# A change to a kernel

A Trainium2 kernel in raw Bass. Each change is traced through the code before it is run; then its result is given, and at the end why.

## The inputs

From the reference program:

~~~python
D_MODEL = 1024
BATCH = 1
SEQ = 1024
DEPTH = 1
CHUNK = 64
Q_BLOCK = 128
EPS = 1e-6
NEG_INF = -1e30
MLA_HEADS = 4
MLA_NOPE = 128
MLA_ROPE = 64
MLA_V = 128
Q_LORA = 256
KV_LORA = 128
ROPE_THETA = 10000.0
RWKV_HEADS = 8
RWKV_HD = 64
RWKV_W = RWKV_HEADS * RWKV_HD
DECAY_LORA = 64
AAA_LORA = 64
GATE_LORA = 128
LNX_EPS = 64e-5
MLA_OUT = MLA_HEADS * MLA_V
MIX_W = MLA_OUT + RWKV_W
MLA_IN = Q_LORA + KV_LORA + MLA_ROPE
RWKV_IN = 3 * RWKV_W + DECAY_LORA + AAA_LORA + GATE_LORA
IN_COLS = MLA_IN + RWKV_IN
MEM_TOKENS = 256
XA_HEADS = 4
XA_HD = D_MODEL // XA_HEADS
PEER_HEADS = 8
N_KEYS = 128
N_EXPERTS = N_KEYS * N_KEYS
PEER_TOPK = 16
PEER_QDIM = 256
PEER_HALF = PEER_QDIM // 2
TOKEN_BLOCK = 128
kernel_name = "hybrid_mla_rwkv7_peer_block"
~~~

The reference program's inputs, by name, type and shape:

~~~text
x: float32 [1, 1024, 1024]
mem: float32 [1, 256, 1024]
positions: int32 [1, 1024]
norm_mix_g: float32 [1, 1024]
w_in: float32 [1, 1024, 2240]
shift_mu: float32 [1, 1792]
q_norm_g: float32 [1, 256]
kv_norm_g: float32 [1, 128]
w_uq: float32 [1, 256, 768]
w_ukv: float32 [1, 128, 1024]
rw_w0: float32 [1, 512]
rw_w_up: float32 [1, 64, 512]
rw_a0: float32 [1, 512]
rw_a_up: float32 [1, 64, 512]
rw_g_up: float32 [1, 128, 512]
rw_k_k: float32 [1, 512]
rw_k_a: float32 [1, 512]
rw_r_k: float32 [1, 8, 64]
rw_lnx_w: float32 [1, 512]
rw_lnx_b: float32 [1, 512]
w_out: float32 [1, 1024, 1024]
norm_xa_g: float32 [1, 1024]
norm_mem_g: float32 [1, 1024]
xa_wq: float32 [1, 1024, 1024]
xa_wk: float32 [1, 1024, 1024]
xa_wv: float32 [1, 1024, 1024]
xa_wo: float32 [1, 1024, 1024]
norm_ffn_g: float32 [1, 1024]
peer_wq: float32 [1, 1024, 2048]
peer_keys: float32 [1, 8, 2, 128, 128]
expert_u: float32 [1, 16384, 1024]
expert_v: float32 [1, 16384, 1024]
final_norm_g: float32 [1024]
~~~

## The kernel

This version passes the check below. Parts that the changes do not touch are left out, as marked.

~~~python
from contextlib import ExitStack
import concourse.bass as bass
import numpy as np
from concourse import mybir
F32 = mybir.dt.float32
F32R = mybir.dt.float32r
I32 = mybir.dt.int32
U32 = mybir.dt.uint32
ALU = mybir.AluOpType
ACT = mybir.ActivationFunctionType
AX = mybir.AxisListType
P = 128
D = 1024
T = 1024
# ... lines 15 to 19 left out
ROPE = 64
# ... lines 21 to 23 left out
PAIRS = 4
CH = 64
# ... lines 26 to 40 left out
class Stage:
# ... lines 42 to 45 left out
    def __exit__(self, *e):
        done = self.stack.__exit__(*e)
# ... lines 48 to 51 left out
    def sb(self, name, shape, dt=F32):
        return self.stack.enter_context(self.nc.sbuf_tensor(f"{self.name}_{name}", shape, dt))
    def psum(self, name, shape, dt=F32):
        return self.stack.enter_context(self.nc.psum_tensor(f"{self.name}_{name}", shape, dt))
    def sem(self, name):
        self.sems.append(self.nc.alloc_semaphore(f"{self.name}_{name}"))
        return self.sems[-1]
    def block(self):
        return self.stack.enter_context(self.nc.Block())
def col(consts, name, i=0, rows=P):
# ... lines 62 to 66 left out
def build_constants(nc, consts, cols_d):
    with Stage(nc, "const") as st:
        loaded, made = st.sem("loaded"), st.sem("made")
# ... lines 70 to 75 left out
        def _(pool):
            nc.gpsimd.memset(consts["ones"][:, :], 1.0)
            nc.gpsimd.memset(consts["eps"][:, 0:1], EPS)
            nc.gpsimd.memset(consts["eps"][:, 1:2], LNX_EPS).then_inc(made, 1)
            nc.gpsimd.memset(consts["ident"][:, :], 0.0).then_inc(made, 1)
            pool.wait_ge(made, 2)
            nc.gpsimd.affine_select(out=consts["ident"][:, :], in_=consts["ident"][:, :], compare_op=ALU.not_equal,
                                    fill=1.0, base=0, pattern=[[-1, P]], channel_multiplier=1).then_inc(made, 1)
            bd = consts["headones"]
            nc.gpsimd.memset(bd[:, :], 1.0).then_inc(made, 1)
            pool.wait_ge(made, 4)
            nc.gpsimd.memset(bd[0:64, 64:128], 0.0).then_inc(made, 1)
            nc.gpsimd.memset(bd[64:128, 0:64], 0.0).then_inc(made, 1)
            rot = consts["rot"]
            nc.gpsimd.memset(rot[:, :], 0.0).then_inc(made, 1)
            pool.wait_ge(made, 7)
            nc.gpsimd.affine_select(out=rot[:, 0:32], in_=rot[:, 0:32], compare_op=ALU.not_equal, fill=-1.0,
# ... lines 93 to 111 stand in the diff
                nc.gpsimd.memset(m4[0:64, i, 64:128], 0.0).then_inc(made, 1)
                n += 1
            nc.gpsimd.affine_select(out=low[:, :], in_=low[:, :], compare_op=ALU.is_ge, fill=0.0, base=-1,
                                    pattern=[[-1, P]], channel_multiplier=1).then_inc(made, 1)
            n += 1
            pool.wait_ge(made, n)
            nc.gpsimd.memset(low[64:128, 0:64], 0.0).then_inc(made, 1)
            n += 1
            pool.wait_ge(made, n)
            for l in range(6):
                b = 1 << l
                v = lv[:, l, :].rearrange("p (j y) -> p j y", y=2 * b)
                nc.gpsimd.memset(v[:, :, b:2 * b], 0.0).then_inc(made, 1)
                n += 1
                pool.wait_ge(made, n)
                nc.gpsimd.affine_select(out=v[:, :, 0:b], in_=v[:, :, 0:b], compare_op=ALU.is_ge, fill=0.0,
                                        base=-b, pattern=[[-2 * b, P // (2 * b)], [0, b]],
                                        channel_multiplier=1).then_inc(made, 1)
                n += 1
                pool.wait_ge(made, n)
                nc.gpsimd.affine_select(out=v[:, :, 0:b], in_=v[:, :, 0:b], compare_op=ALU.is_ge, fill=0.0,
                                        base=2 * b - 1, pattern=[[2 * b, P // (2 * b)], [0, b]],
# ... lines 134 to 145 stand in the diff
    halves = [(a, min(HALF, width - a)) for a in range(0, width, HALF)]
    with Stage(nc, name) as st:
        sq = st.sb("sq", [P, 2, width])
        std = st.sb("std", [P, width])
        sums = [st.psum(f"sums{i}", [P, HALF]) for i in range(len(halves))]
# ... lines 151 to 154 left out
        def _(sp):
            if load is not None:
                for kc in range(KC):
                    sp.dma_start(src[:, kc, :], load[kc]).then_inc(loaded, 16)
        @block.scalar
        def _(act):
            for kc in range(KC):
# ... lines 162 to 165 left out
                nc.scalar.activation(sq[:, kc % 2, :], src[:, kc, :], ACT.Square).then_inc(sq_ready, 1)
# ... lines 167 to 175 left out
                    last = nc.tensor.matmul(sums[i][:, 0:w], consts["ones"][:, :], sq[:, kc % 2, a:a + w],
                                            start=(kc == 0), stop=(kc == KC - 1))
# ... lines 178 to 188 left out
class SplitInput:
    def __init__(self, nc, st, consts, src, gain=None, high=None, low=None, rstd=None):
        self.nc, self.consts, self.src, self.gain = nc, consts, src, gain
        self.high = st.sb("high", [P, KC, T], F32R) if high is None else high
        self.low = st.sb("low", [P, KC, T], F32R) if low is None else low
# ... lines 194 to 203 left out
    def part(self, kc):
        return self.scaled[:, kc % 2, :] if self.gain else self.src[:, kc, :]
    def highs(self, act, loaded=None):
        for kc in range(KC):
# ... lines 208 to 211 left out
            self.nc.scalar.activation(self.high[:, kc, :], self.part(kc), ACT.Copy).then_inc(self.high_ready, 1)
# ... lines 213 to 221 left out
    def add_squares(self, pool):
        for m in range(KC // 2):
# ... lines 224 to 226 left out
            self.nc.gpsimd.tensor_tensor(self.acc[:, m % 2, :], self.sq[:, 0, :], self.sq[:, 1, :],
                                         ALU.add).then_inc(self.sq_added, 1)
# ... lines 229 to 231 left out
            last = self.nc.tensor.matmul(self.sums[:, h, :], self.consts["ones"][:, :],
                                         self.acc[:, m % 2, h * HALF:(h + 1) * HALF],
                                         start=(m == 0), stop=(m == KC // 2 - 1))
# ... lines 235 to 257 left out
class Projection:
# ... lines 259 to 280 left out
    def high(self, act, i, k):
        act.wait_ge(self.w_ready[i], k)
        self.nc.scalar.activation(self.wh[i][:, :], self.raw[i][:, :], ACT.Copy).then_inc(self.w_high, 1)
    def low(self, dve, i, tile):
# ... lines 285 to 293 left out
    def highs(self, act, after=None):
# ... lines 295 to 300 left out
    def first_lows(self, dve, loaded=None):
        dve.nop().then_inc(self.taken, 2)
# ... lines 303 to 318 left out
    def products(self, pe, after=None):
# ... lines 320 to 347 left out
def project_in_stage(nc, consts, x_d, xT, weights, feats_d):
    with Stage(nc, "pin") as st:
# ... lines 350 to 382 left out
        def _(dve):
# ... lines 384 to 388 left out
            def take(i, tile):
                nc.vector.tensor_tensor(raw[i][:, 1:T + 1], proj.product(i), x.rstd[:, :], ALU.mult
                                        ).then_inc(proj.taken, 1)
                at = bass.ds(tile + mu0, 1) if not isinstance(tile, int) else slice(tile + mu0, tile + mu0 + 1)
# ... lines 393 to 444 left out
                nc.tensor.matmul(rot_ps[:, h, :], consts["rot"][:, :], kr[:, h * HALF:(h + 1) * HALF],
                                 start=True, stop=True).then_inc(rot_ready, 1)
# ... lines 447 to 449 left out
                    last = nc.tensor.matmul(sums[:, (f // 2) * 2 + h, :], consts["ones"][:, :],
                                            sq[:, f, h * HALF:(h + 1) * HALF], start=(f != 1), stop=(f != 0))
# ... lines 452 to 474 left out
            nc.vector.tensor_scalar(ang[:, :], ang[:, :], col(consts, "inv", 0, ROPE), None, ALU.mult)
# ... lines 476 to 491 left out
def mla_stage(nc, consts, feats, cos, sin, krope, mix, w_q, w_kv, gates_d):
# ... lines 493 to 496 left out
    before = [sum(groups[:i]) for i in range(NT + 1)]
    with Stage(nc, "mla") as st:
# ... lines 499 to 533 left out
        def _(pe):
            def scores(h, i):
                pe.wait_ge(x_taken, h * takes + (1 + (3 if i == 0 else 3 + i)))
                dst = x[(i + 1) % 2]
# ... lines 538 to 577 left out
                    last = nc.tensor.matmul(x[0][:, a, :], consts["rot"][:, :], qraw[:, a * HALF:(a + 1) * HALF],
                                            start=True, stop=True)
# ... lines 580 to 597 left out
        def _(act):
# ... lines 599 to 604 left out
            nc.scalar.activation(rsum[:, 0:1], consts["ones"][:, 0:1], ACT.Copy).then_inc(x_taken, 1)
            nc.scalar.activation(rsum[:, 1:2], consts["ones"][:, 0:1], ACT.Copy).then_inc(pt_taken, 2)
            with act.Fori(0, MLA_HEADS) as h:
                act.wait_ge(x_full, h * fills + 1)
                act.wait_ge(rope_done, h + 1)
                nc.scalar.activation(qraw[:, :], x[0][0:ROPE, :, :].rearrange("p a b -> p (a b)"),
                                     ACT.Copy).then_inc(x_taken, 1)
                act.wait_ge(x_full, h * fills + 2)
                nc.scalar.activation(qn[:, :], x[1][:, :, :].rearrange("p a b -> p (a b)"),
                                     ACT.Copy).then_inc(x_taken, 1)
                act.wait_ge(x_full, h * fills + 4)
                nc.scalar.activation(kn[:, :], x[1][:, :, :].rearrange("p a b -> p (a b)"),
                                     ACT.Copy).then_inc(x_taken, 1)
                act.wait_ge(x_full, h * fills + 5)
                act.wait_ge(po_taken, h * NT + 2)
                nc.scalar.activation(v[:, :, :].rearrange("p a b -> p (a b)"),
                                     x[0][:, :, :].rearrange("p a b -> p (a b)"), ACT.Copy).then_inc(x_taken, 1)
                exps(h, 0)
                for i in range(NT):
                    for g in range(groups[i]):
# ... lines 625 to 629 left out
                        nc.scalar.activation(prT[i % 2][:, 4 * g:4 * g + m, :], pt[n % 2][:, 0:m, :],
                                             ACT.Copy).then_inc(pt_taken, 1)
# ... lines 632 to 634 left out
        def _(dve):
# ... lines 636 to 657 left out
            with dve.Fori(0, MLA_HEADS) as h:
# ... lines 659 to 664 left out
                nc.vector.tensor_tensor(qr[:, :], qr[:, :], qrot[:, :], ALU.add).then_inc(rope_done, 1)
# ... lines 666 to 673 left out
def rwkv_stage(nc, consts, feats_d, w_up_d, a_up_d, g_up_d, mix):
    decay = float(np.exp(-0.5))
    W = PAIRS * P
    with Stage(nc, "rwkv") as st:
# ... lines 678 to 681 left out
        def tile4(name, n=1):
            return st.sb(name, [P, PAIRS * n, P])
        sgw, al, gate, cum, prev, rem = (tile4(x) for x in ("sgw", "al", "gate", "cum", "prev", "rem"))
        w_t, w_inv, w_prev, w_rem = (tile4(x) for x in ("w_t", "w_inv", "w_prev", "w_rem"))
        kkr, sqk, nrm, kap, b, ta, k2 = (tile4(x) for x in ("kkr", "sqk", "nrm", "kap", "b", "ta", "k2"))
        ktrt = st.sb("ktrt", [P, PAIRS, 2, P])
# ... lines 688 to 700 stand in the diff
        state = [tile4(f"state{c}") for c in range(2)]
        ysb, yc, sqy, std = (tile4(x) for x in ("ysb", "yc", "sqy", "std"))
        bank = [st.psum(f"bank{i}", [P, PAIRS, P]) for i in range(8)]
        rt_keep = tile4("rt_keep")
        per_tile = {}
        def sem(name, n):
            per_tile[name] = (st.sem(name), n)
            return name
        for name, n in (("loaded", 64), ("pre", 2), ("biased", 2), ("gated", 1), ("sig", 2), ("cums", 1), ("kk", 1),
# ... lines 710 to 721 stand in the diff
        def flat(x):
# ... lines 723 to 730 stand in the diff
            def wait(self, name, k):
                s, n = per_tile[name]
                self.eng.wait_ge(s, self.t * n + (self.ahead * n + k))
            def tokens(self):
                if isinstance(self.t, int):
                    return slice((self.t + self.ahead) * P, (self.t + self.ahead + 1) * P)
# ... lines 737 to 748 left out
        def _(sp):
# ... lines 750 to 756 left out
            sp.dma_start(w_up[:, :], w_up_d).then_inc(w_loaded, 16)
            sp.dma_start(a_up[:, :], a_up_d).then_inc(w_loaded, 16)
            sp.dma_start(g_up[:, :], g_up_d).then_inc(w_loaded, 16)
            load(slice(0, P), None)
            with sp.Fori(0, NT - 1) as t:
                start = sp.snap(t * P + P)
                Tile(sp, t).wait("bonus", 1)
                load(bass.ds(start, P), Tile(sp, t))
        @block.tensor
        def _(pe):
# ... lines 767 to 782 left out
                    inc(nc.tensor.matmul(flat(bank[6]), consts["headones"][:, :], flat(sqk), start=True, stop=True),
                        "norms")
            def matrices(w, before):
# ... lines 786 to 796 left out
                        last = nc.tensor.transpose(bank[6 + n % 2][:, f, :], src(f), consts["ident"][:, :])
# ... lines 798 to 800 left out
                        inc(nc.tensor.matmul(flat(bank[0]), consts["headones"][:, :], flat(ysb), start=True,
                                             stop=True), "mean")
                if before:
                    before.wait("sqy", 1)
                    inc(nc.tensor.matmul(flat(bank[1]), consts["headones"][:, :], flat(sqy), start=True, stop=True),
                        "var")
                w.wait("khbh", 1)
                for h in range(2 * PAIRS):
                    f, rows = h // 2, slice(64 * (h % 2), 64 * (h % 2) + 64)
                    if h >= 4:
# ... lines 811 to 824 stand in the diff
                    before.wait("std", 1)
                inc(nc.tensor.matmul(flat(bank[1]), consts["headones"][:, :], flat(rk), start=True, stop=True),
                    "bonus_mm")
                w.wait("masked", 8)
                for h in range(2 * PAIRS):
                    last = nc.tensor.matmul(bank[3][:, h // 2, 64 * (h % 2):64 * (h % 2) + 64], gm[:, h, 0, :],
# ... lines 831 to 849 stand in the diff
                        inc(last, "gate_mm")
# ... lines 851 to 874 stand in the diff
                    for f in range(PAIRS):
                        last = nc.tensor.matmul(bank[c][:, f, :],
                                                nu[rows, 0, 2 * f:2 * f + 2, :].rearrange("p h c -> p (h c)"),
                                                br_t[rows, f, :], start=True, stop=True)
                    inc(last, "at_mm")
                    for f in range(PAIRS):
                        nc.tensor.matmul(bank[2 + c][:, f, :], kr_t[rows, f, :], v_t[rows, f, :],
                                         start=True, stop=False)
                        last = nc.tensor.matmul(bank[2 + c][:, f, :], br_t[rows, f, :],
                                                nu[rows, 1, 2 * f:2 * f + 2, :].rearrange("p h c -> p (h c)"),
                                                start=False, stop=True)
# ... lines 886 to 898 stand in the diff
                    w.wait("state", c + 1)
                    for f in range(PAIRS):
                        last = nc.tensor.matmul(bank[5][:, f, c * CH:(c + 1) * CH], state[c][:, f, :],
                                                q1[:, f, c * CH:(c + 1) * CH], start=False, stop=(c == 1),
                                                skip_group_check=True)
                    if c == 1:
                        inc(last, "y_mm")
                    w.wait("at", c + 1)
# ... lines 907 to 912 left out
            pe.wait_ge(w_loaded, 48)
# ... lines 914 to 916 left out
            inc(nc.tensor.matmul(flat(bank[0]), consts["headones"][:, :], flat(ysb), start=True, stop=True), "mean")
            w.wait("sqy", 1)
            inc(nc.tensor.matmul(flat(bank[1]), consts["headones"][:, :], flat(sqy), start=True, stop=True), "var")
        @block.scalar
        def _(act):
            def prepare(w, step, before):
# ... lines 923 to 933 left out
                if step == 3:
# ... lines 935 to 937 left out
                    if before:
                        before.wait("diag", 2)
# ... lines 940 to 947 left out
            def norm_std(w):
                w.wait("var", 1)
                w.wait("copied", 2)
                inc(nc.scalar.activation(flat(std), flat(bank[1]), ACT.Sqrt, bias=consts["eps"][:, 1:2],
                                         scale=1.0 / CH), "std")
            def matrices(w, before):
                for n, dst in enumerate((rhsU[:, :, 0:64], kr_t, br_t, v_t)):
                    w.wait("trans", n + 1)
                    src = bank[6 + n % 2]
# ... lines 957 to 964 left out
                    norm_std(before)
                    before.wait("q1", 1)
                inc(nc.scalar.activation(rt_keep[:, :, :], ktrt[:, :, 1, :], ACT.Copy), "kept")
                w.wait("ux", 1)
                inc(nc.scalar.activation(rhsU[:, :, 64:128], flat(bank[3]).rearrange("p (h c) -> p h c", c=64),
# ... lines 970 to 980 stand in the diff
                    if l == 2:
                        prepare_next(0)
# ... lines 983 to 989 stand in the diff
                prepare_next(5)
                w.wait("y_mm", 1)
                inc(nc.scalar.activation(flat(ysb), flat(bank[5]), ACT.Copy), "y")
            each_tile(act, prepare, matrices, solve)
            norm_squares(Tile(act, NT - 1))
            norm_std(Tile(act, NT - 1))
        @block.gpsimd
        def _(pool):
# ... lines 998 to 1008 left out
            def norm(w):
# ... lines 1010 to 1014 left out
                w.wait("normed", 2)
                inc(nc.gpsimd.tensor_tensor(yc[:, :, :], yc[:, :, :], cols_over(consts, "lnb", PAIRS, P), ALU.add),
                    "normed")
                w.wait("normed", 3)
                inc(nc.gpsimd.tensor_tensor(flat(yc), flat(yc), flat(bonus_kept), ALU.add), "normed")
# ... lines 1020 to 1041 stand in the diff
                w.wait("bonus", 1)
                inc(nc.gpsimd.tensor_tensor(bonus_kept[:, :, :], bonus[:, :, :], over_heads(consts["ones"][:, :]),
                                            ALU.mult), "copied")
                w.wait("gate", 1)
                inc(nc.gpsimd.tensor_tensor(gate_kept[:, :, :], gate[:, :, :], over_heads(consts["ones"][:, :]),
# ... lines 1047 to 1056 stand in the diff
                for c in range(2):
                    end = w_t[:, :, c * CH + CH - 1:c * CH + CH].broadcast_to([P, PAIRS, P])
                    inc(nc.gpsimd.tensor_tensor(diag[c][:, :, :], over_heads(consts["ident"][:, :]), end, ALU.mult),
                        "diag")
                if before:
# ... lines 1062 to 1072 left out
        def _(dve):
# ... lines 1074 to 1110 left out
                    inc(nc.vector.tensor_tensor(ktrt[:, :, 1, :], rkv[:, 0:4, :], w_t[:, :, :], ALU.mult), "ktrt")
# ... lines 1112 to 1119 left out
            def center(w):
                w.wait("mean", 1)
                w.wait("y", 1)
                w.wait("copied", 2)
                inc(nc.vector.scalar_tensor_tensor(out=flat(yc), in0=flat(bank[0]), scalar=-1.0 / CH, in1=flat(ysb),
                                                   op0=ALU.mult, op1=ALU.add), "yc")
            def invert_std(w, half):
                w.wait("std", 1)
                part = std[:, half * 2:half * 2 + 2, :]
                inc(nc.vector.reciprocal(part, part), "rstd")
            def matrices(w, before):
                if before:
# ... lines 1132 to 1168 stand in the diff
                for c in range(2):
                    w.wait("at_mm", c + 1)
                    nc.vector.tensor_tensor(at[c][:, :, :], bank[c][:, :, :], over_heads(consts["headones"][:, :]),
                                            ALU.mult)
                    w.wait("e_mm", c + 1)
                    nc.vector.tensor_tensor(es[c][:, :, :], bank[2 + c][:, :, :], over_heads(consts["headones"][:, :]),
                                            ALU.mult)
                    dve.drain()
                    w.wait("diag", c + 1)
                    inc(nc.vector.tensor_tensor(flat(at[c]), flat(at[c]), flat(diag[c]), ALU.add), "at")
# ... lines 1179 to 1189 left out
def residual_stage(nc, consts, name, weights, acts, src, dst, load=None):
    with Stage(nc, name) as st:
# ... lines 1192 to 1196 left out
        def _(sp):
            proj.first_loads(sp)
            if load is not None:
                sp.dma_start(src[:, :, :], load.rearrange("k p t -> p k t")).then_inc(loaded, 16)
# ... lines 1201 to 1209 left out
        def _(dve):
# ... lines 1211 to 1213 left out
            def take(i, tile):
                at = bass.ds(tile, 1) if not isinstance(tile, int) else slice(tile, tile + 1)
                nc.vector.tensor_tensor(dst[:, at, :].rearrange("p a t -> p (a t)"),
                                        src[:, at, :].rearrange("p a t -> p (a t)"), proj.product(i),
                                        ALU.add).then_inc(proj.taken, 1)
            proj.takes(dve, take)
def queries_stage(nc, consts, h, weights, q):
    with Stage(nc, "xq") as st:
# ... lines 1222 to 1239 left out
        def _(dve):
            proj.first_lows(dve)
            def take(i, tile):
                at = bass.ds(tile, 1) if not isinstance(tile, int) else slice(tile, tile + 1)
# ... lines 1244 to 1246 left out
def memory_stage(nc, memn, w_k, w_v, k, v):
    hd = D // XH
    with Stage(nc, "kv") as st:
# ... lines 1250 to 1263 left out
        def _(pe):
            for h in range(XH):
                for kind in range(2):
# ... lines 1267 to 1270 left out
                    for a in range(2):
                        part = slice(a * P, (a + 1) * P)
# ... lines 1273 to 1279 left out
        def _(act):
            for h in range(XH):
                for kind, dst in enumerate((k, v)):
                    n = 2 * h + kind
                    act.wait_ge(mm_done, n + 1)
                    nc.scalar.activation(dst[:, h, :], ps[n % 4][:, :], ACT.Copy).then_inc(taken, 1)
def cross_attention_stage(nc, consts, qo, k, v):
    hd = D // XH
    scale = float(hd ** -0.5)
    with Stage(nc, "xa") as st:
# ... lines 1290 to 1301 left out
        def at(i, n=1):
# ... lines 1303 to 1308 left out
        def _(pool):
            nc.gpsimd.tensor_copy(q[:, :, :], qo[:, 0:2, :]).then_inc(q_in, 1)
            nc.gpsimd.tensor_copy(vh[:, :, :].rearrange("p m c -> p (m c)"), v[:, 0, :]).then_inc(v_in, 1)
            with pool.Fori(0, XH - 1) as h:
                pool.wait_ge(s_full, h * 2 + 2)
                nc.gpsimd.tensor_copy(q[:, :, :], qo[:, at(h * 2 + 2, 2), :]).then_inc(q_in, 1)
                pool.wait_ge(po_full, h * 4 + 4)
                nc.gpsimd.tensor_copy(vh[:, :, :].rearrange("p m c -> p (m c)"),
                                      v[:, at(h + 1), :].rearrange("p a c -> p (a c)")).then_inc(v_in, 1)
# ... lines 1318 to 1356 left out
        def _(act):
# ... lines 1358 to 1363 left out
            def transposed(h, s):
                for m in range(2):
                    act.wait_ge(pt_full, h * 4 + (2 * s + m + 1))
                    act.wait_ge(po_taken, h * 4 + (2 * s + 2))
                    nc.scalar.activation(prT[:, m, :], pt[m][:, :, :].rearrange("p a b -> p (a b)"),
                                         ACT.Copy).then_inc(pt_taken, 1)
# ... lines 1370 to 1411 left out
PASSES = ((0, 1, 2), (3, 4, 5))
# ... lines 1413 to 1420 left out
GROUP = 2
HOME_ROWS = 4
WT = 2 * PH
FIRST_UNIT = 3
# ... lines 1425 to 1428 left out
def unit_pieces():
    at, slot = {}, FIRST_UNIT
# ... lines 1431 to 1438 left out
def peer_stage(nc, consts, h, high, low, rstd, w_query, keys_d, expert_u, expert_uv, fin_row, scores_d, hidden_d, gates_d, h_d,
# ... lines 1440 to 1446 left out
    with Stage(nc, "peer") as st:
# ... lines 1448 to 1477 left out
            early_rows = low_home["rows"] + [home.enter_context(nc.sbuf_tensor(f"peer_rows{i}", [P, 2 * D], F32))
                                             for i in range(HOME_ROWS, RING_IN)]
# ... lines 1480 to 1509 left out
        done = [raw[0], raw[1], hid[0], hid[1]]
# ... lines 1511 to 1513 left out
        def pair(i):
# ... lines 1515 to 1537 left out
        def rows(p):
# ... lines 1539 to 1713 left out
                    last = nc.tensor.matmul(ps[2][:, a, :], consts["ones"][:, :],
                                            sq_sum[:, m % 2, a * HALF:(a + 1) * HALF],
                                            start=(m == 0), stop=(m == KC // 2 - 1))
# ... lines 1717 to 1811 left out
        def _(act):
# ... lines 1813 to 1844 left out
            def row_gelu(slot):
                if slot in gelu_at:
                    g = gelu_at[slot]
                    part = slice(GROUP * g, GROUP * g + GROUP)
# ... lines 1849 to 1865 left out
            def squares(p):
# ... lines 1867 to 1875 left out
                part = slice(first, first + len(PASSES[p]))
# ... lines 1877 to 1933 left out
        def _(dve):
# ... lines 1935 to 1953 left out
            def take(j):
# ... lines 1955 to 1957 left out
                nc.vector.tensor_tensor(q[j % 2][:, :], pair(j % 2), rstd[:, :], ALU.mult).then_inc(w_taken, 1)
            def choose(n, piece):
# ... lines 1960 to 2002 left out
                if piece == 5:
# ... lines 2004 to 2017 left out
                    else:
                        nc.vector.tensor_scalar(idx[:, n, :], flat_e[:, :], float(T), tok[:, tile:tile + 1], ALU.mult,
                                                ALU.add).then_inc(idx_ready, 1)
# ... lines 2021 to 2032 left out
            def row_sums(slot):
# ... lines 2034 to 2036 left out
                part = slice(GROUP * g, GROUP * g + GROUP)
# ... lines 2038 to 2040 left out
                for p in range(GROUP * g, GROUP * g + GROUP):
                    dve.drain()
                    nc.vector.scalar_tensor_tensor(out=acc[tile][:, :], in0=rows(p)[0][:, D:2 * D],
                                                   scalar=pre[:, p:p + 1], in1=acc[tile][:, :], op0=ALU.mult,
                                                   op1=ALU.add).then_inc(row_used, 1)
# ... lines 2046 to 2061 left out
            def others(p):
                for i in range(len(PASSES[p])):
# ... lines 2064 to 2066 left out
                    nc.vector.tensor_copy(done[i][:, HALF:D], ps[(p * len(PASSES[0]) + i) % 4][:, 1, :]).then_inc(other_out, 1)
            def normalize(p):
                first = p * len(PASSES[0])
                part = std[:, first:first + len(PASSES[p])]
                dve.wait_ge(rooted, p + 1)
                nc.vector.reciprocal(part, part).then_inc(inverted, 1)
# ... lines 2073 to 2091 left out
            nc.vector.tensor_copy(identr[:, :], consts["ident"][:, :])
# ... lines 2093 to 2142 left out
def build(nc, a, out):
    with ExitStack() as ctx:
        def sb(name, shape, dt=F32):
            return ctx.enter_context(nc.sbuf_tensor(name, shape, dt))
        consts = {"cols": sb("cols", [P, NCOLS]), "ones": sb("ones", [P, P]), "eps": sb("eps", [P, 2]),
                  "ident": sb("ident", [P, P])}
        rstd = sb("rstd", [P, T])
# ... lines 2150 to 2156 stand in the diff
        scores_d = nc.dram_tensor("scores_d", (NT * PH, P, 2, NK), F32).ap()
        h_d = nc.dram_tensor("h_d", (KC, P, T), F32).ap()
        hidden_d = nc.dram_tensor("hidden_d", (NK, P, T), F32).ap()
        gates_d = nc.dram_tensor("gates_d", (NK, P, T), F32).ap()
        build_constants(nc, consts, a["cols"])
# ... lines 2162 to 2184 left out
        low = deep.enter_context(nc.sbuf_tensor("low", [P, KC, T], F32R))
        deep.close()
        with ExitStack() as home:
            rows = [home.enter_context(nc.sbuf_tensor(f"rows{i}", [P, 2 * D], F32)) for i in range(HOME_ROWS)]
        low_home = {"rows": rows, "rest": [sb(f"rest{p}", [P, KC, HALF]) for p in range(2)]}
        high_home = {"rows": [sb(f"late_rows{i}", [P, 2 * D]) for i in range(RING_OUT)],
                     "in": [sb(f"late_in{i}", [P, 2 * D]) for i in range(2)]}
        peer_stage(nc, consts, lower, high, low, rstd, a["peer_wq"], a["peer_keys"], a["expert_u"], a["expert_uv"], a["fin_row"], scores_d,
                   hidden_d, gates_d, h_d, out, low_home, high_home)
def layout(inputs):
    def blocks(w, n):
        k = w.shape[0] // P
        return np.ascontiguousarray(w.reshape(k, P, w.shape[1] // n, n).transpose(2, 1, 0, 3))
    def tiles(w):
        return blocks(w, P).reshape(-1, P, KC * P)
    def vec(name, rows=P):
# ... lines 2201 to 2223 left out
    half = np.float32(10000.0) ** (-np.arange(0, ROPE, 2, dtype=np.float32) / np.float32(ROPE))
# ... lines 2225 to 2252 left out
~~~

## The check

Each version is built for the chip and then run in the instruction-level simulator with its race detector on. The run must end, and the outputs must be finite and agree with the reference within bounds. A version can fail by a data race, a semaphore race, a deadlock, NaN or inf, wrong values, a read of memory that it has not written, or a refusal by the build. The simulator fills memory that was never written with NaN and refuses most reads of bytes that still belong to an earlier tile.

## Change 1, to the kernel above

~~~diff
--- before.py
+++ after.py
@@ -93,19 +93,17 @@
                                     base=-32, pattern=[[-1, 32]], channel_multiplier=1)
             nc.gpsimd.affine_select(out=rot[:, 32:64], in_=rot[:, 32:64], compare_op=ALU.not_equal, fill=1.0,
                                     base=0, pattern=[[-1, 32]], channel_multiplier=1).then_inc(made, 1)
-            m4 = consts["mask4"]
-            nc.gpsimd.memset(m4[:, 0:2, :], 1.0)
-            nc.gpsimd.memset(m4[:, 3, :], 1.0).then_inc(made, 1)
+            m4 = consts["gram_masks"]
+            nc.gpsimd.memset(m4[:, :, :], 1.0).then_inc(made, 1)
             lv = consts["level"]
             nc.gpsimd.memset(lv[:, :, :], 1.0).then_inc(made, 1)
             low = consts["lower"]
             nc.gpsimd.memset(low[:, :], 1.0).then_inc(made, 1)
-            nc.gpsimd.memset(m4[:, 2, :], 0.0).then_inc(made, 1)
-            n = 12
-            for i in (0, 1, 3):
+            n = 11
+            for i in range(3):
                 pool.wait_ge(made, n)
                 nc.gpsimd.affine_select(out=m4[:, i, :], in_=m4[:, i, :], compare_op=ALU.is_ge, fill=0.0,
-                                        base=-1 if i % 2 == 0 else 0, pattern=[[1, P]],
+                                        base=0 if i else -1, pattern=[[1, P]],
                                         channel_multiplier=-1).then_inc(made, 1)
                 n += 1
                 pool.wait_ge(made, n)
@@ -134,12 +132,9 @@
                                         channel_multiplier=-1).then_inc(made, 1)
                 n += 1
                 pool.wait_ge(made, n)
-            v = m4[:, 2, :].rearrange("p (j y) -> p j y", y=2)[:, :, 1]
-            nc.gpsimd.affine_select(out=v, in_=v, compare_op=ALU.not_equal, fill=1.0, base=0,
-                                    pattern=[[-2, 64]], channel_multiplier=1).then_inc(made, 1)
             sm = consts["scanmask"]
             nc.gpsimd.memset(sm[:, :], 1.0).then_inc(made, 1)
-            n += 2
+            n += 1
             pool.wait_ge(made, n)
             nc.gpsimd.memset(sm[:, :].rearrange("p (c t) -> p c t", t=CH)[:, :, 0:1], 0.0).then_inc(made, 1)
 def norm_stage(nc, consts, name, src, gain, dst, width, load=None):
@@ -688,13 +683,13 @@
         kh, bh, krm, brm, rk, bonus = (tile4(x) for x in ("kh", "bh", "krm", "brm", "rk", "bonus"))
         rhsU = st.sb("rhsU", [P, 2 * PAIRS, P])
         kr_t, br_t, v_t = (tile4(x) for x in ("kr_t", "br_t", "v_t"))
-        gm = st.sb("gm", [P, 2 * PAIRS, 4, P])
-        lb = [tile4(f"lb{e}") for e in range(2)]
-        xi = [tile4(f"xi{e}") for e in range(2)]
-        yi = [tile4(f"yi{e}") for e in range(2)]
-        level_t = st.sb("level_t", [P, 6, P])
+        gm = st.sb("gm", [P, 2 * PAIRS, 3, P])
+        def blocks4(name):
+            return st.sb(name, [P, PAIRS, CH])
+        lb, xi, yi, pe_s = ([blocks4(f"{x}{e}") for e in range(2)] for x in ("lb", "xi", "yi", "pe_s"))
+        level, level_t = st.sb("level", [P, 6, CH]), st.sb("level_t", [P, 6, CH])
+        unit, lower = st.sb("unit", [P, CH]), st.sb("lower", [P, CH])
         bonus_kept, gate_kept = tile4("bonus_kept"), tile4("gate_kept")
-        pe_s = [tile4(f"pe_s{e}") for e in range(2)]
         nu = st.sb("nu", [P, 2, 2 * PAIRS, 64])
         at, diag, es = ([tile4(f"{x}{c}") for c in range(2)] for x in ("at", "diag", "es"))
         q1 = tile4("q1")
@@ -710,12 +705,13 @@
                         ("sqk", 1), ("norms", 1), ("sqrt", 1), ("k2", 1), ("exps", 4), ("ktrt", 1), ("khbh", 1),
                         ("rem", 1), ("rk", 2), ("kept", 1), ("gate_mm", 1), ("gate", 1), ("bonus_mm", 1), ("bonus", 1),
                         ("trans", 4), ("trans_taken", 4), ("gram", 8), ("masked", 8), ("lb_mm", 2), ("lb", 2),
-                        ("ux", 1), ("ux_taken", 1), ("preset", 2), ("copied", 2), ("inv", 12), ("inv_t", 10), ("p_mm", 10), ("p_taken", 10),
-                        ("z_mm", 10), ("u_mm", 2), ("nu", 2), ("at_mm", 2), ("e_mm", 2), ("diag", 2), ("at", 2),
+                        ("ux", 1), ("ux_taken", 1), ("preset", 4), ("copied", 2), ("inv", 12), ("inv_t", 10), ("p_mm", 5), ("p_taken", 10),
+                        ("z_mm", 9), ("u_mm", 1), ("nu", 2), ("at_mm", 2), ("e_mm", 2), ("diag", 2), ("at", 2),
                         ("q_mm", 1), ("q1", 1), ("chain", 2), ("state", 2), ("y_mm", 1), ("y", 1), ("mean", 1),
                         ("yc", 1), ("sqy", 1), ("var", 1), ("std", 1), ("rstd", 2), ("normed", 4), ("done", 1)):
             sem(name, n)
-        w_loaded, masks_made, blocks_seen = (st.sem(x) for x in ("w_loaded", "masks_made", "blocks_seen"))
+        w_loaded, masks_made, blocks_seen, operands_seen = (st.sem(x) for x in (
+            "w_loaded", "masks_made", "blocks_seen", "operands_seen"))
         block = st.block()
         def inc(ins, name, n=1):
             return ins.then_inc(per_tile[name][0], n)
@@ -723,8 +719,15 @@
             return x[:, :, :].rearrange("p a b -> p (a b)")
         def over_heads(c):
             return c.unsqueeze(1).broadcast_to([P, PAIRS, P])
+        def over_blocks(c):
+            return c.unsqueeze(1).broadcast_to([P, PAIRS, CH])
         def where(masks, l):
-            return over_heads(masks[:, l, :]).bitcast(U32)
+            return over_blocks(masks[:, l, :]).bitcast(U32)
+        def in_bank(e, low=0):
+            return bank[e][:, low:low + 2, :].rearrange("p a (g c) -> p (a g) c", c=CH)
+        def chunk(c):
+            return slice(CH * c, CH * c + CH)
+        ROUNDS = (((0, 0), (1, 1)), ((0, 1), (1, 0)))
         class Tile:
             def __init__(self, eng, t, ahead=0):
                 self.eng, self.t, self.ahead = eng, t, ahead
@@ -811,14 +814,19 @@
                         w.wait("masked", h - 3)
                     nc.tensor.matmul(bank[2 + h % 4][:, 0:2, :], kh[rows, f, :], ktrt[rows, f, :, :],
                                      start=True, stop=True)
-                    inc(nc.tensor.matmul(bank[2 + h % 4][:, 2:4, :], bh[rows, f, :], ktrt[rows, f, :, :],
+                    inc(nc.tensor.matmul(bank[2 + h % 4][:, 2, :], bh[rows, f, :], ktrt[rows, f, 1, :],
                                          start=True, stop=True), "gram")
                 for e in range(2):
-                    rows = slice(64 * e, 64 * e + 64)
                     w.wait("trans_taken", 3 + e)
+                pe.nop().then_inc(operands_seen, 1)
+                for turned in range(2):
                     for f in range(PAIRS):
-                        last = nc.tensor.matmul(bank[6 + e][:, f, :], ktrt[rows, f, 0, :], bh[rows, f, :],
-                                                start=True, stop=True)
+                        for c in range(2):
+                            for e in range(2):
+                                rows = slice(64 * e, 64 * e + 64)
+                                x, y = ktrt[rows, f, 0, chunk(c)], bh[rows, f, chunk(c)]
+                                last = nc.tensor.matmul(in_bank(6 + e, 2 * turned)[chunk(c), f, :], y if turned else x,
+                                                        x if turned else y, start=True, stop=True)
                     inc(last, "lb_mm")
                 w.wait("rk", 2)
                 if before:
@@ -831,19 +839,23 @@
                                             flat(v_t)[:, h * 64:(h + 1) * 64], start=True, stop=True)
                 inc(last, "ux")
             def solve(w, prepare_next):
+                def blocks(dst, x, y):
+                    pe.nop().then_inc(operands_seen, 1)
+                    for pair in ROUNDS:
+                        for f in range(PAIRS):
+                            for e, c in pair:
+                                rows = chunk(c)
+                                last = nc.tensor.matmul(in_bank(dst + e)[rows, f, :], x[e][rows, f, :], y[e][rows, f, :],
+                                                        start=True, stop=True)
+                    return last
                 for l in range(1, 6):
-                    for e in range(2):
-                        if l == 1:
-                            w.wait("lb", e + 1)
-                        if l == 1 and e == 1:
-                            w.wait("bonus", 1)
-                        w.wait("inv", 2 * (l - 1) + e + 1)
-                        for f in range(PAIRS):
-                            last = nc.tensor.matmul(bank[e][:, f, :], lb[e][:, f, :], xi[e][:, f, :],
-                                                    start=True, stop=True)
-                        inc(last, "p_mm")
                     if l == 1:
-                        w.wait("inv_t", 1)
+                        w.wait("lb", 2)
+                        w.wait("bonus", 1)
+                    w.wait("inv", 2 * l)
+                    inc(blocks(0, lb, xi), "p_mm")
+                    if l == 1:
+                        w.wait("inv_t", 2)
                         for f in range(PAIRS):
                             last = nc.tensor.matmul(bank[6][:, f, :], g_up[:, f * P:(f + 1) * P], gd[:, :],
                                                     start=True, stop=True)
@@ -851,24 +863,22 @@
                         w.wait("ux_taken", 1)
                     elif l > 2:
                         prepare_next(l - 1)
-                    for e in range(2):
-                        w.wait("p_taken", 2 * (l - 1) + e + 1)
-                        w.wait("inv_t", 2 * (l - 1) + e + 1)
-                        for f in range(PAIRS):
-                            last = nc.tensor.matmul(bank[2 + e][:, f, :], yi[e][:, f, :], pe_s[e][:, f, :],
-                                                    start=True, stop=True)
-                            if l < 5:
-                                last = nc.tensor.matmul(bank[4 + e][:, f, :], pe_s[e][:, f, :], yi[e][:, f, :],
-                                                        start=True, stop=True)
-                        inc(last, "z_mm")
+                    w.wait("p_taken", 2 * l)
+                    w.wait("inv_t", 2 * l)
+                    inc(blocks(2, yi, pe_s), "z_mm")
+                    if l < 5:
+                        inc(blocks(4, pe_s, yi), "z_mm")
                     if l == 2:
                         prepare_next(1)
-                for e in range(2):
-                    w.wait("inv", 10 + e + 1)
+                w.wait("inv", 12)
+                pe.nop().then_inc(operands_seen, 1)
+                for pair in ROUNDS:
                     for f in range(PAIRS):
-                        last = nc.tensor.matmul(bank[e][:, f, :], xi[e][:, f, :], rhsU[:, 2 * f + e, :],
-                                                start=True, stop=True)
-                    inc(last, "u_mm")
+                        for e, c in pair:
+                            rows = chunk(c)
+                            last = nc.tensor.matmul(bank[e][rows, f, :], xi[e][rows, f, :], rhsU[rows, 2 * f + e, :],
+                                                    start=True, stop=True)
+                inc(last, "u_mm")
                 w.wait("nu", 2)
                 for c in range(2):
                     rows = slice(64 * c, 64 * c + 64)
@@ -886,13 +896,13 @@
                     inc(last, "e_mm")
                 for h in range(2 * PAIRS):
                     f, rows = h // 2, slice(64 * (h % 2), 64 * (h % 2) + 64)
-                    last = nc.tensor.matmul(bank[4][rows, f, :], nu[:, 0, h, :], gm[:, h, 3, :], start=True, stop=True)
+                    last = nc.tensor.matmul(bank[4][rows, f, :], nu[:, 0, h, :], gm[:, h, 2, :], start=True, stop=True)
                 inc(last, "q_mm")
                 for h in range(2 * PAIRS):
                     f, rows = h // 2, slice(64 * (h % 2), 64 * (h % 2) + 64)
                     nc.tensor.matmul(bank[5][rows, f, :], flat(v_t)[:, h * 64:(h + 1) * 64], gm[:, h, 1, :],
                                      start=(h < 2), stop=False, skip_group_check=True)
-                    nc.tensor.matmul(bank[5][rows, f, :], nu[:, 1, h, :], gm[:, h, 3, :],
+                    nc.tensor.matmul(bank[5][rows, f, :], nu[:, 1, h, :], gm[:, h, 2, :],
                                      start=False, stop=False, skip_group_check=True)
                 w.wait("q1", 1)
                 for c in range(2):
@@ -970,11 +980,11 @@
                                          ACT.Copy), "ux_taken")
             def solve(w, prepare_next):
                 for l in range(1, 6):
+                    w.wait("p_mm", l)
+                    if l >= 2:
+                        w.wait("z_mm", 2 * l - 2)
                     for e in range(2):
-                        w.wait("p_mm", 2 * (l - 1) + e + 1)
-                        if l >= 2:
-                            w.wait("z_mm", 2 * (l - 2) + e + 1)
-                        inc(nc.scalar.activation(flat(pe_s[e]), flat(bank[e]), ACT.Copy), "p_taken")
+                        inc(nc.scalar.activation(pe_s[e][:, :, :], in_bank(e), ACT.Copy), "p_taken")
                     if l == 1:
                         w.wait("gate_mm", 1)
                         inc(nc.scalar.activation(flat(gate), flat(bank[6]), ACT.Copy), "gate")
@@ -983,7 +993,7 @@
                     if l > 1:
                         prepare_next(l - 1)
                 for e in range(2):
-                    w.wait("u_mm", e + 1)
+                    w.wait("u_mm", 1)
                     inc(nc.scalar.activation(nu[:, :, :, :].rearrange("p w (f e) c -> p e f w c", e=2)[:, e],
                                              bank[e][:, :, :].rearrange("p f (w c) -> p f w c", w=2),
                                              ACT.Copy), "nu")
@@ -1020,22 +1030,29 @@
                 w.wait("normed", 4)
                 inc(nc.gpsimd.tensor_tensor(mix[:, 4:8, w.tokens()], yc[:, :, :], gate_kept[:, :, :], ALU.mult), "done")
             def make_masks():
-                nc.gpsimd.memset(level_t[:, :, :], 1.0).then_inc(masks_made, 1)
-                pool.wait_ge(masks_made, 1)
-                n = 1
-                for l in range(1, 6):
+                ones, n = consts["ones"], 0
+                def made(ins):
+                    nonlocal n
+                    n += 1
+                    ins.then_inc(masks_made, 1)
+                    pool.wait_ge(masks_made, n)
+                for c in range(2):
+                    rows = chunk(c)
+                    made(nc.gpsimd.tensor_tensor(level[rows, :, :], consts["level"][rows, :, rows],
+                                                 ones[rows, 0:CH].unsqueeze(1).broadcast_to([CH, 6, CH]), ALU.mult))
+                    for dst, src in ((lower, consts["lower"]), (unit, consts["ident"])):
+                        made(nc.gpsimd.tensor_tensor(dst[rows, :], src[rows, rows], ones[rows, 0:CH], ALU.mult))
+                made(nc.gpsimd.memset(level_t[:, :, :], 1.0))
+                for l in range(6):
                     b = 1 << l
-                    v = level_t[:, l, :].rearrange("p (j y) -> p j y", y=2 * b)
-                    nc.gpsimd.memset(v[:, :, 0:b], 0.0).then_inc(masks_made, 1)
-                    nc.gpsimd.affine_select(out=v[:, :, b:2 * b], in_=v[:, :, b:2 * b], compare_op=ALU.is_ge, fill=0.0,
-                                            base=0, pattern=[[-2 * b, P // (2 * b)], [0, b]],
-                                            channel_multiplier=1).then_inc(masks_made, 1)
-                    n += 2
-                    pool.wait_ge(masks_made, n)
-                    nc.gpsimd.affine_select(out=v[:, :, b:2 * b], in_=v[:, :, b:2 * b], compare_op=ALU.is_ge, fill=0.0,
-                                            base=b - 1, pattern=[[2 * b, P // (2 * b)], [0, b]],
-                                            channel_multiplier=-1).then_inc(masks_made, 1)
-                    n += 1
+                    for c in range(2):
+                        v = level_t[chunk(c), l, :].rearrange("p (j y) -> p j y", y=2 * b)
+                        made(nc.gpsimd.memset(v[:, :, 0:b], 0.0))
+                        for base, step in ((0, -1), (b - 1, 1)):
+                            made(nc.gpsimd.affine_select(out=v[:, :, b:2 * b], in_=v[:, :, b:2 * b], fill=0.0,
+                                                         compare_op=ALU.is_ge, base=base,
+                                                         pattern=[[2 * step * b, CH // (2 * b)], [0, b]],
+                                                         channel_multiplier=-step))
             def keep(w, before):
                 if before:
                     before.wait("done", 1)
@@ -1047,10 +1064,10 @@
                                             ALU.mult), "copied")
             def matrices(w, before):
                 if before:
-                    before.wait("u_mm", 2)
-                for e in range(2):
-                    inc(nc.gpsimd.tensor_tensor(yi[e][:, :, :], over_heads(consts["ident"][:, :]),
-                                                over_heads(consts["ident"][:, :]), ALU.mult), "preset")
+                    before.wait("u_mm", 1)
+                for x in xi + yi:
+                    inc(nc.gpsimd.tensor_tensor(x[:, :, :], over_blocks(unit[:, :]), over_blocks(unit[:, :]), ALU.mult),
+                        "preset")
                 if before:
                     before.wait("at", 2)
                 w.wait("exps", 4)
@@ -1132,37 +1149,35 @@
                     center(before)
                 for h in range(2 * PAIRS):
                     w.wait("gram", h + 1)
-                    inc(nc.vector.tensor_tensor(gm[:, h, :, :], bank[2 + h % 4][:, :, :], consts["mask4"][:, :, :],
+                    inc(nc.vector.tensor_tensor(gm[:, h, :, :], bank[2 + h % 4][:, 0:3, :], consts["gram_masks"][:, :, :],
                                                 ALU.mult), "masked")
                 dve.drain()
-                gv = gm[:, :, :, :].rearrange("p (f e) w c -> p f e w c", e=2)
+                w.wait("lb_mm", 1)
                 for e in range(2):
-                    w.wait("lb_mm", e + 1)
-                    inc(nc.vector.tensor_tensor(lb[e][:, :, :], bank[6 + e][:, :, :], over_heads(consts["lower"][:, :]),
-                                                ALU.mult), "lb")
-                    inc(nc.vector.tensor_tensor(xi[e][:, :, :], gv[:, :, e, 2, :], over_heads(consts["ident"][:, :]),
-                                                ALU.add), "inv")
+                    inc(nc.vector.tensor_tensor(lb[e][:, :, :], in_bank(6 + e), over_blocks(lower[:, :]), ALU.mult), "lb")
+                w.wait("preset", 4)
+                w.wait("lb_mm", 2)
+                dve.nop().then_inc(blocks_seen, 1)
+                for e in range(2):
+                    inc(nc.vector.copy_predicated(xi[e][:, :, :], where(level_t, 0), in_bank(6 + e, 2)), "inv")
                 w.wait("bonus_mm", 1)
                 inc(nc.vector.tensor_tensor(bonus[:, :, :], bank[1][:, :, :], rkv[:, 8:12, :], ALU.mult), "bonus")
                 for e in range(2):
-                    w.wait("preset", e + 1)
-                    dve.nop().then_inc(blocks_seen, 1)
-                    inc(nc.vector.copy_predicated(yi[e][:, :, :], where(consts["level"], 0), bank[6 + e][:, :, :]),
-                        "inv_t")
+                    inc(nc.vector.copy_predicated(yi[e][:, :, :], where(level, 0), in_bank(6 + e)), "inv_t")
                 if before:
-                    for half in range(2):
-                        invert_std(before, half)
+                    for part in range(2):
+                        invert_std(before, part)
                 dve.drain()
             def solve(w, prepare_next):
-                dve.wait_ge(masks_made, 16)
+                dve.wait_ge(masks_made, 43)
                 for l in range(1, 6):
-                    for e in range(2):
-                        w.wait("z_mm", 2 * (l - 1) + e + 1)
+                    for n, (dst, masks, src, done) in enumerate(((xi, level_t, 2, "inv"), (yi, level, 4, "inv_t"))):
+                        if l == 5 and n:
+                            continue
+                        w.wait("z_mm", 2 * l - 1 + n)
                         dve.nop().then_inc(blocks_seen, 1)
-                        inc(nc.vector.copy_predicated(xi[e][:, :, :], where(level_t, l), bank[2 + e][:, :, :]), "inv")
-                        if l < 5:
-                            inc(nc.vector.copy_predicated(yi[e][:, :, :], where(consts["level"], l),
-                                                          bank[4 + e][:, :, :]), "inv_t")
+                        for e in range(2):
+                            inc(nc.vector.copy_predicated(dst[e][:, :, :], where(masks, l), in_bank(src + e)), done)
                     if l > 1:
                         prepare_next(l - 1)
                     dve.drain()
@@ -2150,7 +2165,7 @@
         deep = ctx.enter_context(ExitStack())
         lower = deep.enter_context(nc.sbuf_tensor("act_lower", [P, KC, T], F32))
         front = ctx.enter_context(ExitStack())
-        for name, shape in (("headones", [P, P]), ("rot", [ROPE, P]), ("mask4", [P, 4, P]), ("level", [P, 6, P]),
+        for name, shape in (("headones", [P, P]), ("rot", [ROPE, P]), ("gram_masks", [P, 3, P]), ("level", [P, 6, P]),
                             ("lower", [P, P]), ("scanmask", [P, 4 * P])):
             consts[name] = front.enter_context(nc.sbuf_tensor(name, shape, F32))
         feats_d = nc.dram_tensor("feats_d", (NF, P, T), F32).ap()
~~~

### Trace

1. The hunks in order.
- Constants: `mask4` [P,4,P] becomes `gram_masks` [P,3,P]; `made` starts at `n = 11`; the slot-2 select is removed and `n += 1`.
- Buffers: `gm` has 3 slots; `lb, xi, yi, pe_s` become [P,4,64]; new `level, level_t` [P,6,64] and `unit, lower` [P,64].
- Counts: `preset` 4, `p_mm` 5, `z_mm` 9, `u_mm` 1; new `operands_seen`.
- Helpers: `over_blocks`, `in_bank`, `chunk`, `ROUNDS`.
- PE `matrices`: the second gram matmul is narrowed; the `lb_mm` matmuls become 64×64 blocks into banks 6 and 7.
- PE `solve`: `blocks` into banks 0 to 5, the `u_mm` blocks, and `gm` index 3 becomes 2.
- ACT: the `p_mm`, `z_mm` and `u_mm` waits.
- Pool: `make_masks`, and presets of `xi + yi`.
- DVE: the `gm`, `lb`, `xi`, `yi` writes and `masks_made` 43.
- `build`: the rename.

2. `made`. It stands at 7 at `wait_ge(made, 7)`. The rot select gives 8, the m4 memset 9, lv 10 and low 11, which matches `n = 11`. At the end only the `sm` memset increments, so `n += 1` is right. The masks were slot 0 strict and slots 1 and 3 inclusive; now slot 0 has base -1 and slots 1 and 2 base 0. New slot 2 equals old slot 3.

3. Gram. `bh × ktrt[rows, f, 1, :]` goes to `bank[..][:, 2, :]`, the product that used to fill column group 3. DVE reads `[:, 0:3, :]`, and all three groups are written. The second `start=True` clears bits only, and nothing accumulates there.

4. `masks_made`. The copies give 2×3 = 6, the memset makes 7, and 6 levels × 2 chunks × 3 adds 36, for 43 in all. That matches `wait_ge(masks_made, 43)`. Each `made` waits on itself, so the Pool cores are ordered. For `step=-1` the pattern is `-2b` with multiplier +1 and base 0; for `step=1` it is `2b` with multiplier -1 and base b-1. Both reproduce the old selects. For c=1 the view starts at partition 64, and the mask is right only if the channel index counts from the view's start. The Trainium skill does not say; this stays open as a wrong-values risk.

5. Are the new masks ordered before DVE's `matrices`? DVE waits for `masks_made` only in `solve`. `where(level_t, 0)` and `where(level, 0)` are read after `w.wait("preset", 4)`. If Pool runs `make_masks` before its first `matrices`, the presets follow the wait at 43 and these reads are ordered. `unit` is read by Pool itself after its `made` wait. The call site of `make_masks` is left out.

6. Is `lower` ordered? The read is `nc.vector.tensor_tensor(lb[e], in_bank(6 + e), over_blocks(lower[:, :]), ...)`, and it comes before `w.wait("preset", 4)`. The old line read `consts["lower"]`, written in an earlier stage. The new `lower` is written by Pool in this stage. The printed DVE waits before the read on tile 0 are `gram` 1 to 8 and `lb_mm` 1. The printed PE waits behind those are `w_loaded`, `khbh`, `masked` and `trans_taken`. None names `masks_made` or `preset`. An indirect order would need a Pool increment in `prepare` issued after `make_masks`. Pool's `prepare` and the call site are left out, so no printed line closes this and none proves it open.

7. Per-tile counts.
- `p_mm`: one per l, 5 in all; ACT waits for l.
- `z_mm`: 2 for each of l=1..4, plus 1, gives 9. DVE waits `2l-1+n`, which is 1, 2 at l=1, then 5, 6 at l=3 and 9 at l=5.
- `inv`: 2 + 10 = 12. PE waits 2, 4, …, 10 and then 12.
- `inv_t`: 2 + 8 = 10. PE waits 2l, ending at 10.
- `p_taken` 10, `lb_mm` 2 (one per `turned`), `lb` 2, `u_mm` 1, `preset` 4.
Every count meets its constant, so no wait asks for a count that its increments do not add up to.

8. SBUF reuse. ACT overwrites `pe_s` at level l after `z_mm` 2l-2, which is `blocks(4, pe_s, yi)` of level l-1; the skill states that matmuls complete in program order. DVE overwrites `yi` after `z_mm` 2l, when both readers are done, and `xi` after `z_mm` 2l-1, later than `blocks(0, lb, xi)`. Pool presets `xi` after `before.wait("u_mm", 1)`, which follows the last PE read of `xi`. That in turn followed `inv` 12, the last DVE write.

9. PSUM reuse. Banks 0 and 1 at level l+1 follow PE's own `p_taken` 2l wait. Banks 2 and 3 follow `inv` 2l, and banks 4 and 5 follow `inv_t` 2l, both waited before the new writes. The gate matmul into bank 6 waits `inv_t` 2, after `lb` 2 and `inv` 2, so every DVE read of bank 6 is finished.

10. Does DVE read banks 6 and 7 while PE still writes them? `in_bank(6 + e, 2 * turned)` places turned 0 in columns 0:256 and turned 1 in columns 256:512 of the same bank. `inc(last, "lb_mm")` fires once after the 16 matmuls of turned 0. PE has no wait before turned 1 and goes straight on to write `in_bank(6 + e, 2)[chunk(c), f, :]`, both banks and all four quadrants. DVE passes `w.wait("lb_mm", 1)` and reads `in_bank(6)` and `in_bank(7)` on all 128 partitions. `w.wait("lb_mm", 2)` stands only after those two reads. In the old code `lb_mm` e+1 marked a whole bank finished, and the other matmuls went to the other bank. The Trainium skill's page "PSUM — Partial Sum Buffer" states that a TensorE write and a VectorE read on one bank × quadrant collide even at disjoint columns. The bytes differ, but the bank and quadrant are shared and nothing orders the two. This is a bank conflict, first met on tile 0.

11. Row tiles on PE. In the `lb_mm` loop the row tile is e and the bank is 6+e, so different row tiles use different banks. In `blocks`, round one pairs (0,0) and (1,1), which are separate banks. Round two then writes bank 0 from row tile 1 directly after row tile 0 wrote it, but on partitions 64-127 against 0-63. The collision measured on that page was for one bank × quadrant, while the vendor text it quotes names the whole bank. This is a lesser, possible conflict in `solve`.

12. Values and operands. Stationary, moving and output slices start at partition 0 or 64 with 64 columns. Each DVE instruction takes one PSUM tensor, and Pool touches SBUF only. `xi` level 0 is now the unit block plus the transposed product under `level_t[0]` (row even, column row+1), the entries the removed slot 2 selected. SBUF use shrinks.

13. Weighing. The counts balance, so a hang is unlikely. The unordered access of step 10 is in the printed lines on every tile and comes in the first `matrices`: PE writes of turned 1 against DVE's `lb` reads of banks 6 and 7. Whether it is reported depends on a check by bank rather than by byte. The open `lower` read of step 6 falls on the same instruction and is the same kind of fault. The risks of steps 11 and 4 come later. The forecast is a data race.

Verdict before the run: it fails with a data race (chance of passing: 36 in 100).

### Result

The version failed with a data race.

~~~text
PsumBankConflict: PSUM bank conflict (core 0): DVE READ(rwkv_bank6) and the earlier PE WRITE(rwkv_bank6) both use PSUM bank 6, partitions 0-31, and nothing orders them: the earlier instruction is PE instruction #1414 and engine DVE is only synchronized with PE instructions through #1401.
Prior Instruction I-1569 :  PE Matmult out=[dt.float32@rwkv_bank6_set+448:[[512, 64], [1, 64]]] in=[dt.float32@rwkv_ktrt_set+768:[[1024, 64], [1, 64]], dt.float32@rwkv_bh_set+384:[[512, 64], [1, 64]]] start_tensor_calc=True stop_tensor_calc=True tile_size=(64, 64) tile_position=(0, 0) 
Current Instruction I-2880 : DVE TensorTensor wait:S[rwkv_lb_mm]>=1 out=[dt.float32@rwkv_lb0_set:[[256, 128], [1, 256]]] in=[dt.float32@rwkv_bank6_set:[[512, 128], [1, 256]], dt.float32@rwkv_lower_set:[[64, 128], [0, 4], [1, 64]]] op=AluOpType.mult  update:S[rwkv_lb]++1
~~~

## Trying a fix

Step 10 found this. DVE I-2880 waits for `lb_mm` 1, PE #1401; I-1569, #1414, is the 13th `turned` 1 matmul, at 256 + 3*64 = 448 in bank 6. `lb` must wait for `lb_mm` 2. Moving `preset` up too covers step 6's `lower`.

~~~diff
--- before.py
+++ after.py
@@ -1153,10 +1153,9 @@
                                                 ALU.mult), "masked")
                 dve.drain()
-                w.wait("lb_mm", 1)
-                for e in range(2):
-                    inc(nc.vector.tensor_tensor(lb[e][:, :, :], in_bank(6 + e), over_blocks(lower[:, :]), ALU.mult), "lb")
                 w.wait("preset", 4)
                 w.wait("lb_mm", 2)
                 dve.nop().then_inc(blocks_seen, 1)
+                for e in range(2):
+                    inc(nc.vector.tensor_tensor(lb[e][:, :, :], in_bank(6 + e), over_blocks(lower[:, :]), ALU.mult), "lb")
                 for e in range(2):
                     inc(nc.vector.copy_predicated(xi[e][:, :, :], where(level_t, 0), in_bank(6 + e, 2)), "inv")
~~~

After `lb_mm` 2 all 32 block matmuls are finished before DVE reads bank 6 or 7. No count changes, and both waits already stood before the `xi` copies, so they bring no new cycle unless left-out code needs `lb` earlier. The `preset` wait likely orders `lower`, if `make_masks` runs before Pool's first `matrices`. The main remaining risk is a fault hidden behind this one, such as the row tiles in `solve` or the half masks. Chance of passing: 80 in 100.

The patched version passed the check.

The failed run shows the `lb` read of bank 6 unordered against a `turned` 1 write, and with the read moved behind `lb_mm` 2 the check passes; the patched version was not run on a chip. That wait cures the conflict and gives up overlap of the `lb` reads with the `turned` 1 matmuls. The earlier `preset` wait is extra order: no run tested it alone, and "covers step 6's `lower`" guesses where `make_masks` is called. `masks_made` 43 waited there would name the masks directly.

## Why change 1 failed

The rule that decides the case is in the Trainium skill's page "PSUM — Partial Sum Buffer": a TensorE write and a VectorE read on one bank × quadrant collide even at disjoint columns. In the earlier kernel `lb_mm` e+1 marked bank 6+e as wholly written.

On a chip (not run), where the two overlap in time, that page reports a `PSUM_COLLISION` error and wrong read data, and near the edge of the overlap wrong data even without the error.

The trace in hindsight. Step 10 decided it, with the right cause and pair.

Step 12 is false in "with 64 columns": the `u_mm` matmuls move `rhsU[rows, 2 * f + e, :]` into `bank[e][rows, f, :]`, 128 columns. Step 11 is false in "directly after": the (1,1) matmul into bank 1 lies between the two bank 0 writes.

The message settles step 13's doubt: the check goes by bank and quadrant. Steps 5 and 6 rested on left-out lines. The patched version reads `lower` after `w.wait("preset", 4)`, so its pass does not tell whether the earlier place of that read was ordered. It also keeps step 4's partition-64 selects and step 11's row tiles; the simulator accepts both, the chip is not run.

To carry over. When a change packs two groups of matmul outputs into different columns of one PSUM bank, check that a reader of the first group on another engine is ordered against every matmul into that bank × quadrant, not only those of its own columns: it waits for the last one, or the later matmuls wait for its read.
